# A change to a kernel

A Trainium2 kernel in raw Bass. Each change is traced through the code before it is run; then its result is given, and at the end why.

## The inputs

From the reference program:

~~~python
D_MODEL = 1024
BATCH = 1
SEQ = 512
DEPTH = 1
DEC_BATCH = 8
DEC_SEQ = 16
PAST_LEN = 512
CHUNK = 64
D_CONV = 1024
CONV_W = 3
N_RET_HEADS = 4
RET_DK = 256
RET_DV = 512
D_RET_QK = N_RET_HEADS * RET_DK
D_RET_V = N_RET_HEADS * RET_DV
D_FF = 2816
ROPE_BASE = 10000.0
LN_EPS = 1e-5
GN_EPS = 1e-6
ALPHA = (2 * DEPTH) ** 0.25
BETA = (8 * DEPTH) ** -0.25
SPLITS = (D_CONV, D_CONV, D_CONV, D_RET_QK, D_RET_QK, D_RET_V, D_RET_V, D_MODEL, D_MODEL)
D_IN = sum(SPLITS)
kernel_name = "hybrid_shortconv_retention_macaron_deepnorm_step"
_drawn_inputs = setup_inputs
def setup_inputs(seed: int = 0) -> dict:
    key = jax.random.key(seed)
    ks = jax.random.split(key, 24)
    f32 = jnp.float32
    def nrm(k, shape, scale):
        return jax.random.normal(k, shape, f32) * scale
    def gain(k):
        return 1.0 + nrm(k, (DEPTH, D_MODEL), 0.02)
    def bias(k):
        return nrm(k, (DEPTH, D_MODEL), 0.02)
    col_scale = jnp.concatenate([
        jnp.full((n,), BETA if i in (2, 5) else 1.0, f32) for i, n in enumerate(SPLITS)])
    return {
        "x_prompt": nrm(ks[0], (BATCH, SEQ, D_MODEL), 1.0),
        "x_sample": nrm(ks[1], (DEC_BATCH, DEC_SEQ, D_MODEL), 1.0),
        "cache_conv": nrm(ks[2], (DEPTH, DEC_BATCH, CONV_W - 1, D_CONV), 1.0),
        "state_ret": nrm(ks[3], (DEPTH, DEC_BATCH, N_RET_HEADS, RET_DK, RET_DV), 1.0),
        "ln1_g": gain(ks[4]),
        "ln1_b": bias(ks[5]),
        "ffn1_w_up": nrm(ks[6], (DEPTH, D_MODEL, 2 * D_FF), D_MODEL ** -0.5),
        "ffn1_w_down": nrm(ks[7], (DEPTH, D_FF, D_MODEL), BETA * D_FF ** -0.5),
        "w_in": nrm(ks[8], (DEPTH, D_MODEL, D_IN), D_MODEL ** -0.5) * col_scale,
        "conv_w": nrm(ks[9], (DEPTH, CONV_W, D_CONV), CONV_W ** -0.5),
        "w_conv_br": nrm(ks[10], (DEPTH, D_CONV, D_MODEL), BETA * D_CONV ** -0.5),
        "w_ret_br": nrm(ks[11], (DEPTH, D_RET_V, D_MODEL), BETA * D_RET_V ** -0.5),
        "w_out": nrm(ks[12], (DEPTH, D_MODEL, D_MODEL), BETA * D_MODEL ** -0.5),
        "ln2_g": gain(ks[13]),
        "ln2_b": bias(ks[14]),
        "ffn2_w_up": nrm(ks[15], (DEPTH, D_MODEL, 2 * D_FF), D_MODEL ** -0.5),
        "ffn2_w_down": nrm(ks[16], (DEPTH, D_FF, D_MODEL), BETA * D_FF ** -0.5),
        "ln3_g": gain(ks[17]),
        "ln3_b": bias(ks[18]),
    }
def setup_inputs(seed=0):
    import zlib
    import numpy as np
    out = dict(_drawn_inputs(seed))
    spreads = {}
    factors = {'ln2_g': 2.717, 'ln2_b': 2.836, 'ln3_g': 2.875, 'ln3_b': 2.903}
    for name, (base, spread) in spreads.items():
        noise = np.random.default_rng([zlib.crc32(name.encode()), seed]).standard_normal(out[name].shape)
        drawn = base * np.exp(spread * noise) if base else spread * noise
        out[name] = __import__('jax').numpy.asarray(drawn.astype(out[name].dtype))
    for name, factor in factors.items():
        out[name] = (out[name] * factor).astype(out[name].dtype)
    return out
~~~

## The kernel

This version passes the check below. Parts that the changes do not touch are left out, as marked.

~~~python
from contextlib import ExitStack
import concourse.bass as bass
import numpy as np
from concourse import mybir
D = 1024
NP, NS_, TS = 512, 8, 16
NT = NP + NS_ * TS
TT = NT // 128
PT = NP // 128
HALF = NT // 2
KT = D // 128
D_FF = 2816
FT = D_FF // 128
PAIRS = 10
GROUPS = (2, 4, 4, 4, 4, 4)
# ... lines 16 to 20 left out
EARLY = 3
FIRST_UNITS = 3
FIRST_HI = 4
# ... lines 24 to 30 stand in the diff
FFN_CHUNKS = 4 + FT
QUADS = 2 * PAIRS
NQRAW = 2
# ... lines 34 to 52 stand in the diff
QUAD_COUNT = (QUADS, len(PROJECTIONS), QUADS)
QUAD_START = (0, QUADS, QUADS + len(PROJECTIONS))
QUAD_GROUP = (4, len(PROJECTIONS), 4)
PROJ = QUAD_START[1]
PROJ_BANKS = 2 * 4 + 3 * QUADS + 2 * TT * len(GROUPS) + 2 * TT + 2 * 4
HEADS_BANKS = PROJ_BANKS + 3 * len(PROJECTIONS) + 1 + 2 * 2 + 2 * KT
def stage_of(n):
    return sum(n >= at for at in QUAD_START[1:])
# ... lines 61 to 70 left out
def swishes(q):
    return sum(is_swish(p) for p in range(q))
# ... lines 73 to 76 left out
def spills(q, parity):
    return sum(is_spilled(p) for p in range(parity, q, 2))
def gates_made(q):
    return 4 + sum(is_gate(p) for p in range(q + 1))
# ... lines 81 to 83 left out
    def __init__(self, at=0):
        self.at = at
# ... lines 86 to 89 left out
    def add(self, k=1):
        self.at += k
# ... lines 92 to 128 left out
def chained(n, product):
    stage = stage_of(n)
    return 4 * QUAD_START[stage] + LINK[stage][local(n), product] + 1
def operand(n, what):
    stage = stage_of(n)
# ... lines 134 to 142 left out
def build_layer(nc, a):
# ... lines 144 to 146 left out
    with ctx:
        def sb(name, shape, dt=f32):
            return ctx.enter_context(nc.sbuf_tensor(name, shape, dt))
        def sem(name):
            return ctx.enter_context(nc.semaphore(name))
        z = sb("z", [128, TT, D])
        xh_at = (nc.sbuf_base + 31) // 32 * 32
        xh = sb("xh", [128, KT, NT], f32r)
        xl_at = (nc.sbuf_base + 31) // 32 * 32
        xl = sb("xl", [128, KT, NT], f32r)
        assert xl_at == xh_at + 4 * KT * NT
        raw_at = (nc.sbuf_base + 31) // 32 * 32
        raw = sb("raw", [128, NSPL, D])
        wl = nc.alloc_sbuf_tensor_at("wl", [128, NSPL, D], f32r, offset=raw_at)
        wh = sb("wh", [128, NSPL, D], f32r)
# ... lines 162 to 174 left out
        class Region:
            def __init__(self, at=slab):
                self.at = at
            def take(self, name, shape, dt=f32):
                at = self.at
                self.at += -(-4 * int(np.prod(shape[1:])) // 32) * 32
                assert self.at <= end, (name, self.at, end)
                return nc.alloc_sbuf_tensor_at(name, shape, dt, offset=at)
            def level_with(self, other_at):
                self.at += (other_at - self.at) % LEVEL
# ... lines 185 to 217 left out
        om = Region(og_at)
        ogh, ogl = om.take("ogh", [128, 4, NT], f32r), om.take("ogl", [128, 4, NT], f32r)
        qx = hm.take("qx", [128, 2, 144])
        gate_r = Region(xh_at).take("gate_r", [128, KT, NT])
        mix = Region(xl_at).take("mix", [128, KT, NT])
# ... lines 223 to 225 left out
        kd, on5 = Region(hm.at).take("kd", [128, TT, DK]), hm.take("on5", [128, DV])
# ... lines 227 to 232 left out
        ogt = Region(hm.at).take("ogt", [128, 1280])
        sc = hm.take("sc", [128, 1424])
        rot = Region(rot_at).take("rot", [128, 2, NT])
        on = Region(hm.at).take("on", [128, 5, DV])
        qkr = Region(hm.at)
# ... lines 238 to 240 left out
        rope = Region(hm.at).take("rope", [128, 2, NT])
        sk = Region(og_at)
        k4 = [sk.take(n, [128, DK], f32r) for n in ("k4h", "k4l")]
        sv = Region(hm.at + 2 * 4 * NT)
        v4 = [sv.take(n, [128, DV], f32r) for n in ("v4h", "v4l")]
        sg = hm.take("sg", [128, 4, NT])
        z_kept = Region(sums_at).take("z_kept", [128, TT, D])
        y = Region(sums_at).take("y", [128, TT, D])
        squares = t32[:, :, 0:D]
        cm = Region(sums_at)
# ... lines 251 to 262 stand in the diff
            return wh[:, s, :] if s < NSPL else wh_x[s - NSPL][:, :]
# ... lines 264 to 276 stand in the diff
        quad_hi, quad_ready = sem("quad_hi"), sem("quad_ready")
        chain_full, chain_copied = sem("chain_full"), sem("chain_copied")
        y_full = sem("y_full")
        c22_made, quad_summed = sem("c22_made"), sem("quad_summed")
        sig_made, h_summed, h_hi = sem("sig_made"), sem("h_summed"), sem("h_hi")
        t_summed, t_hi, t_ready = sem("t_summed"), sem("t_hi"), sem("t_ready")
        chunk_used = sem("chunk_used")
# ... lines 284 to 302 left out
        z_ready = sem("z_ready")
# ... lines 304 to 317 left out
        def cols(k, w, of):
            return of[:, k * w:(k + 1) * w]
# ... lines 320 to 337 left out
        def pair(b):
            return ps[:, b:b + 2, 0:HALF]
# ... lines 340 to 343 left out
        def gated_parts(n):
            dp, pt = (n // 2, n % 2) if n < 4 else (n - 4, None)
            dvs = slice(2 * dp, 2 * dp + 2)
            if n < 4:
                def part(t):
                    return t[:, dvs, 256 * pt:256 * pt + 256].rearrange("p k (t r) -> p t k r", t=2)
                tmp = ogt[:, 512 * pt:512 * pt + 512].rearrange("p (t k r) -> p t k r", t=2, k=2)
                return part(ogh), part(ogl), tmp, part(sg)
            at = 1024 if n == 4 else 0
            return (ogh[:, dvs, NP:NT], ogl[:, dvs, NP:NT],
                    ogt[:, at:at + 256].rearrange("p (k r) -> p k r", k=2), sg[:, dvs, NP:NT])
        U_V, U_K, U_SC, U_O0, U_OP, U_G, U_T = 0, 5, 10, 14, 15, 19, 21
# ... lines 356 to 366 stand in the diff
            def load(n):
# ... lines 368 to 387 stand in the diff
                if n == QUAD_START[stage] + QUAD_COUNT[stage] + (NQRAW if stage == 0 else 0):
                    return
                for part, what in ((0, S3), (1, A22)):
                    slot = 2 * (n % NQRAW) + part
                    if n >= NQRAW:
                        sync.wait_ge(quad_ready, operand(n - NQRAW, what))
                    sync.dma_start(qraw[:, slot, :], a["quads"][2 * n + part]).then_inc(quad_loaded[slot], 16)
                qk.add()
            def load_x(n):
                half, ks = X_PIECES[n]
                c, f = slice(half * HALF, (half + 1) * HALF), slice(ks[0], ks[-1] + 1)
                sync.dma_start(xin[:, f, c], a["x_T"][:, f, c]).then_inc(x_in[n], 16)
            def ffn(k):
                if k == 0:
                    load_x(0)
                load(1)
# ... lines 404 to 407 left out
                load(2)
                if k == 1:
                    sync.wait_ge(merged_ready, KT)
                    for slot in range(4):
                        sync.wait_ge(state_out[slot], 32 * H)
                load_quad(2 * k)
# ... lines 414 to 425 stand in the diff
                what, j = PROJECTIONS[q]
                if is_gate(q):
                    sync.wait_ge(gate_made, gates_made(q))
                    at = 2 * int(what[2])
                    dst = a["gate_c" if what[1] == "c" else "gate_r"][:, at:at + 2, :]
                elif is_swish(q):
# ... lines 432 to 434 left out
                           a["swish"][h0:h1 + 1, :, m0, :].rearrange("h p c -> p h c"))
                else:
                    sync.wait_ge(psum_free, PROJ_BANKS + 3 * (q + 1))
# ... lines 438 to 448 stand in the diff
                sync.dma_start(a["gate_c"][:, 0:2, :], yr[:, 0:2, :]).then_inc(gates_saved, 16)
                sync.dma_start(a["gate_r"][:, 0:2, :], yr[:, 2:4, :]).then_inc(gates_saved, 16)
# ... lines 451 to 453 left out
                load(2)
# ... lines 455 to 462 left out
                load(KT - 3)
            def head_loads(i):
                load(HEAD_CHUNKS - 2)
# ... lines 466 to 473 left out
            for i in range(H - 1):
                head_loads(i)
                load(2)
# ... lines 477 to 480 left out
            for n in range(KT // 2):
                ms = slice(2 * n, 2 * n + 2)
                sync.dma_start(gate_r[:, ms, :], a["gate_r"][:, ms, :]).then_inc(gate_r_in[n], 16)
                sync.dma_start(mix[:, ms, :], a["mix"][:, ms, :]).then_inc(mix_in[n], 16)
                if n in (0, 2):
                    load(1)
            load(KT)
# ... lines 488 to 490 left out
            for half in range(2):
                sync.wait_ge(y_done, 2 + half)
                sync.dma_start(cols(half, 512, y_rows(TT - 1)), cols(half, 512, y[:, TT - 1, :])).then_inc(y_out, 16)
            assert (ck.at, qk.at) == (CHUNKS, sum(QUAD_COUNT))
        @block.gpsimd
        def _(pool):
            ck, hk, qk = Count(FIRST_HI), Count(FIRST_HI), Count()
            def high(n):
# ... lines 499 to 540 stand in the diff
                if n == QUAD_START[stage] + QUAD_COUNT[stage]:
                    return
                c0, c1 = 2 * (n % NQRAW), 2 * (n % NQRAW) + 1
# ... lines 544 to 550 left out
                    pool.wait_ge(quad_ready, operand(n - 1, S3))
                pool.tensor_tensor(qs[:, 2, :], qraw[:, c0, 0:512], qraw[:, c0, 512:1024],
                                   ALU.add).then_inc(pool_sums, 1)
# ... lines 554 to 588 stand in the diff
                    sums(1)
                    low()
                for _ in range(len(PROJECTIONS) - 5):
# ... lines 592 to 594 left out
            for _ in range(KT - 1 + H * HEAD_CHUNKS + KT - 1):
                high(ck(2))
                low()
            low()
# ... lines 599 to 604 left out
        def _(pe):
            ck, bk, hr, zr, hd, kc = (Count() for _ in range(6))
            owed = [False]
            def mm(out, lhs, rhs, start, stop, adds=False):
                ins = nc.tensor.matmul(out, lhs, rhs, start=start, stop=stop, skip_group_check=adds)
                if owed[0]:
                    owed[0] = False
                    ins.then_inc(chunk_used, 1)
# ... lines 613 to 623 left out
            def chunk():
                s = slot_of(ck.at)
                ck.add()
                if ck() > FIRST_HI:
                    pe.wait_ge(chunk_split, ck(-FIRST_HI))
                elif ck() > 1:
                    pe.wait_ge(first_low, ck(1))
                return s
            def idle_products(n, b):
                for _ in range(n):
                    mm(ps[:, b, 0:HALF], ones[:, 0:128], ones[:, :], True, True)
            def unit(w_of, x_hi, x_lo, kts, x_wait=None):
                b = bank(2)
                for half in range(2):
                    c = slice(half * HALF, (half + 1) * HALF)
                    for k in range(kts):
                        if x_wait:
                            x_wait(half, k)
                        last = mm3(ps[:, (b + half) % 8, 0:HALF], w_of(k), (x_hi[:, k, c], x_lo[:, k, c]),
                                   k == 0, k == kts - 1)
                    last.then_inc(psum_full, 1)
            def by_halves(own, w_ofs, x, kts, before_half, chunk_each=False, before_unit=None,
                          before_k=None):
                for half in range(2):
                    before_half(half)
                    c = slice(half * HALF, (half + 1) * HALF)
                    for u, w_of in enumerate(w_ofs):
                        if before_unit:
                            before_unit(half, u)
                        for k in range(kts):
                            if before_k:
                                before_k(half, u, k)
                            last = mm3(ps[:, (own + 2 * u) % 8 + half, 0:HALF], w_of(k),
                                       (x[0][:, k, c], x[1][:, k, c]), k == 0, k == kts - 1)
# ... lines 658 to 673 stand in the diff
                owed[0] = True
            def natural(n_chunks, l_hi, l_lo, before=None, led=None):
                b0 = bk.at - LEAD if led is not None else bk.at
                def product(s, k, t):
                    if k == 0:
                        bank()
                    tok, kk = slice(t * 128, (t + 1) * 128), k % 2
                    last = mm3(ps[:, (b0 + t) % 8, :], (l_hi[:, k, tok], l_lo[:, k, tok]),
                               (cols(kk, 512, w_hi(s)), cols(kk, 512, w_lo(s))),
# ... lines 683 to 685 left out
                for c in range(n_chunks):
                    leads = led is not None and c == 0
                    s = led if leads else chunk()
                    for kk in range(2):
                        if before and not leads:
                            before(2 * c + kk)
                        for t in range(LEAD if leads else 0, TT):
                            product(s, 2 * c + kk, t)
# ... lines 694 to 707 stand in the diff
                    for kk in range(2):
                        pe.wait_ge(merged_ready, 2 * c + kk + 1)
                        for t in range(TT):
                            product(s, 0, 2 * c + kk, t)
                    owed[0] = True
                pe.wait_ge(merged_ready, KT)
                parts = []
                for half, c in [(0, KT // 2 - 1)] + [(1, c) for c in range(KT // 2)]:
                    parts.append((chunk(), half, c))
# ... lines 717 to 723 stand in the diff
                    owed[0] = True
# ... lines 725 to 738 stand in the diff
                        product(led, 0, kk, t)
                owed[0] = by_tile
                parts = [] if by_tile else [(led, 0, 0)]
                for n, (half, k0) in enumerate(((1, 0), (0, 2), (1, 2))):
                    parts.append((chunk(), half, k0))
                    if n:
                        pe.wait_ge(h_ready, h0 + 4)
                    for t in range(EARLY):
                        for kk in range(2):
                            product(parts[-1][0], half, k0 + kk, t)
                if by_tile:
                    for t in range(EARLY, TT):
                        for s, half, k0 in parts:
# ... lines 752 to 758 stand in the diff
                        owed[0] = True
                bk.add(2 * TT - LEAD)
            def first_down():
                slots, b0 = [], bk.at
                def product(n, t, k):
                    tok = slice(t * 128, (t + 1) * 128)
                    last = mm3(ps[:, (b0 + n * TT + t) % 8, :], (hh[:, k, tok], hl[:, k, tok]),
                               (cols(k, 512, w_hi(slots[n])), cols(k, 512, w_lo(slots[n]))), k == 0, k == 1)
# ... lines 767 to 769 left out
                for k in range(2):
                    pe.wait_ge(h_ready, hr(k + 1))
                    for n, t in wide:
                        if k == 0:
                            if t == 0:
                                slots.append(chunk())
                            bank()
                        product(n, t, k)
                        if k == 1 and (n, t) == (0, TT - 1):
                            owed[0] = True
# ... lines 780 to 783 left out
                owed[0] = True
            def lead_down():
                pe.wait_ge(h_ready, hr(2))
                s = chunk()
                for t in range(LEAD):
                    b, tok = bank(), slice(t * 128, (t + 1) * 128)
                    for kk in range(2):
                        mm3(ps[:, b, :], (hh[:, kk, tok], hl[:, kk, tok]),
# ... lines 792 to 809 left out
            def quad(n):
# ... lines 811 to 814 left out
                if local(n) == 0:
                    pe.wait_ge(t_ready, 4 * stage_of(n) + 4)
# ... lines 817 to 827 left out
                elif stage_of(n) == 1:
                    unit_of_chunk()
# ... lines 830 to 838 left out
            def x_piece(half, k):
                for n, (h, ks) in enumerate(X_PIECES):
# ... lines 841 to 844 left out
            def ffn(first):
                if not first:
                    first_units()
                if first:
# ... lines 849 to 858 stand in the diff
                    if g:
                        for q in range(4):
                            led = quad(n)
# ... lines 862 to 865 left out
                    elif g < len(GROUPS) - 1:
# ... lines 867 to 869 left out
                    else:
                        last_down(led, h0, not first)
                    hr.add(tiles)
            def to_T(pieces):
                kept = zr.at // TT * 2 * TT
                for t, q in pieces:
                    b = bank()
                    if q == 0:
                        zr.add()
                        pe.wait_ge(z_ready, zr())
                    for k in range(4):
                        last = nc.tensor.transpose(cols(k, 128, ps[:, transposed_bank(b, t, q), :]),
                                                   cols(4 * q + k, 128, z[:, t, :]), ident[:, :])
                        if owed[0]:
                            owed[0] = False
                            last.then_inc(chunk_used, 1)
# ... lines 886 to 893 left out
            def first_units():
                own, kept = bk.at, (zr.at - EARLY) * 2
                slots = []
# ... lines 897 to 921 left out
            def transposed(srcs, done=True):
                b = bank()
                for k, src in enumerate(srcs):
                    last = nc.tensor.transpose(cols(k, 128, ps[:, b, :]), src, ident[:, :])
                    if owed[0]:
                        owed[0] = False
                        last.then_inc(chunk_used, 1)
# ... lines 929 to 956 left out
            def head(i):
# ... lines 958 to 986 left out
                for dp in range(2):
                    for t in range(0, PT, 2):
                        transposed([cols(2 * dp + k, 128, on[:, 1 + t + n, :]) for n in range(2) for k in range(2)])
                cross(1, i)
                assert bk.at - u0 == U_SP
                for d in range(2):
                    b = bank()
                    c = slice(d * 128, (d + 1) * 128)
# ... lines 995 to 998 left out
                assert bk.at - u0 == U_T5
                pe.wait_ge(psum_free, u0 + U_O1 + 1)
                for dp in range(2):
                    transposed([cols(2 * dp + k, 128, o) for k in range(2) for o in (on[:, 0, :], on5[:, :])])
                assert bk.at - u0 == U_S1A
                state_products(1, (0, 1))
                assert bk.at - u0 == U_OUT
                for m in range(4):
                    s = chunk()
                    w_ofs = [lambda k, u=u: (cols(2 * k + u, 128, w_hi(s)), cols(2 * k + u, 128, w_lo(s)))
# ... lines 1009 to 1012 left out
                    else:
                        for w_of in w_ofs:
                            unit(w_of, ogh, ogl, 4)
                    owed[0] = True
                    if m == 0:
                        state_products(1, (2, 3))
# ... lines 1019 to 1025 stand in the diff
                unit_of_chunk()
                unit_of_chunk(zh, zl, lambda half, k: pe.wait_ge(conv_ready, k + 1))
                for _ in range(KT - 1):
                    unit_of_chunk(zh, zl)
# ... lines 1030 to 1033 left out
            assert bk.at == HEADS_BANKS
# ... lines 1035 to 1039 left out
            assert ck.at == CHUNKS
        @block.scalar
        def _(act):
            bk, root, ad, sn, hi, kept = (Count() for _ in range(6))
# ... lines 1044 to 1054 left out
            def ln_load(k):
                act.dma_start(lng[:, :], a[f"ln{k}_g"].to_broadcast([128, D])).then_inc(ln_in, 16)
                act.dma_start(lnb[:, :], a[f"ln{k}_b"].to_broadcast([128, D])).then_inc(ln_in, 16)
# ... lines 1058 to 1068 left out
            def chain_copy(n, product, out, **kw):
                act.wait_ge(chain_full, chained(n, product))
                copy(out, ps[:, roles[n][0], 0:HALF], **kw).then_inc(chain_copied, 1)
# ... lines 1072 to 1076 left out
            def x_hi_parts(stage):
                for j, t in enumerate((0, 2, 1, 3)):
                    act.wait_ge(t_summed, 4 * stage + j + 1)
# ... lines 1080 to 1176 left out
            def to_T(pieces):
                copied = []
                for t, q in pieces:
                    b = transposed_bank(full(), t, q)
                    part = slice(4 * q, 4 * q + 4), slice(t * 128, (t + 1) * 128)
# ... lines 1182 to 1184 left out
                for part, x in copied:
                    kept.add()
                    act.wait_ge(x_low, kept())
                    copy(xin[:, part[0], part[1]], x).then_inc(x_kept, 1)
# ... lines 1189 to 1192 left out
            def first_hi_part(c, part=slice(0, D)):
                act.wait_ge(raw_loaded[c % NSPL], 16 * (c // NSPL + 1))
                copy(wh[:, c % NSPL, part], raw[:, c % NSPL, part]).then_inc(first_hi, 1)
# ... lines 1196 to 1205 left out
            act.wait_ge(chunk_split, FFN_CHUNKS - FIRST_HI)
# ... lines 1207 to 1254 left out
            def merge_hi(ms):
                for m in ms:
                    act.wait_ge(merged_sum, m + 1)
                    copy(xh[:, m, :], yr[:, m, :]).then_inc(merged_hi, 1)
# ... lines 1259 to 1273 left out
            def head(i):
# ... lines 1275 to 1311 left out
                def gated_hi(n):
                    act.wait_ge(psum_free, bk(1))
                    hi, _, tmp, _ = gated_parts(n)
# ... lines 1315 to 1352 left out
            act.wait_ge(z_ready, 2 * TT)
# ... lines 1354 to 1380 left out
        def _(dve):
# ... lines 1382 to 1398 left out
            def split(hi, lo, x):
                step(V.tensor_copy(hi, x))
                after()
                return tt(lo, x, hi.bitcast(f32), ALU.subtract)
            def quad_lo_part(n, what):
                lo.add()
                assert lo.at == operand(n, what)
                dve.wait_ge(quad_hi, lo())
                tt(quad_slot(wql, what), quad_source(n, what), quad_slot(wqh, what).bitcast(f32),
                   ALU.subtract).then_inc(quad_ready, 1)
# ... lines 1409 to 1418 left out
            def x_sums(stage):
                dve.wait_ge(psum_free, bk())
                b11, b12 = xin[:, 0:4, 0:HALF], xin[:, 0:4, HALF:NT]
                b21, b22 = xin[:, 4:8, 0:HALF], xin[:, 4:8, HALF:NT]
                n1, n2, t3, t4 = (four(t32[:, j, :]) for j in range(4))
# ... lines 1424 to 1429 stand in the diff
                dve.wait_ge(t_summed, t0 + 3)
                V.scalar_tensor_tensor(out=t4, in0=n2, scalar=-1.0, in1=b21, op0=ALU.mult,
                                       op1=ALU.subtract).then_inc(t_summed, 1)
            def x_lo_parts(stage, js=range(4)):
                dve.wait_ge(t_summed, 4 * stage + 4)
                for j, t in list(enumerate((0, 2, 1, 3)))[js[0]:js[-1] + 1]:
                    dve.wait_ge(t_hi, 4 * stage + j + 1)
                    tt(tl[:, t, :], t32[:, t, :], th[:, t, :].bitcast(f32), ALU.subtract).then_inc(t_ready, 1)
            def plain_tile(u):
# ... lines 1439 to 1448 left out
                tt(hl[:, u, :], h32[:, :], hh[:, u, :].bitcast(f32), ALU.subtract).then_inc(h_ready, 1)
            def h_lo_part(n):
# ... lines 1451 to 1454 left out
                tt(by_tile(hl[:, at:at + 2, :]), quad_tile(1), by_tile(h.bitcast(f32)),
                   ALU.subtract).then_inc(h_ready, 2)
# ... lines 1457 to 1470 left out
            def conv_sample(j):
                def seqs(v, m):
                    return tile(v, m)[:, NP:NT].rearrange("p (s r) -> p s r", s=NS_)
                parts = [(seqs(ccbuf, m), seqs(cy, m), cache[:, 2 * j + m, :, :], 2 * j + m) for m in range(2)]
# ... lines 1475 to 1511 left out
            def quad(n):
# ... lines 1513 to 1536 left out
                tt(c[:, 3, :], pu[:, n % 2, 2, :], ps[:, w, 0:HALF], ALU.subtract).then_inc(c22_made, 1)
# ... lines 1538 to 1546 left out
                tt(c[:, 0:2, :], pu[:, n % 2, 0:2, :], ps[:, y:y + 2, 0:HALF], ALU.add).then_inc(psum_free, banks_of(n))
# ... lines 1548 to 1578 left out
            def projections():
# ... lines 1580 to 1596 left out
                for k in range(KT):
                    dve.wait_ge(conv_hi, k + 1)
                    tt(zl[:, k, :], yr[:, k, :], zh[:, k, :].bitcast(f32), ALU.subtract).then_inc(conv_ready, 1)
# ... lines 1600 to 1683 left out
            def scale_and_shift(tiles):
                for t in tiles:
# ... lines 1686 to 1688 left out
                    V.scalar_tensor_tensor(out=z[:, t, :], in0=z[:, t, :], scalar=rt[:, 2, t:t + 1],
                                           in1=lnb[:, :], op0=ALU.mult, op1=ALU.add).then_inc(z_ready, 1)
# ... lines 1691 to 1773 left out
            def to_T(pieces):
                for t, q in pieces:
                    b = transposed_bank(full(), t, q)
                    act_result()
                    part = slice(4 * q, 4 * q + 4), slice(t * 128, (t + 1) * 128)
                    tt(xl[:, part[0], part[1]], ps[:, b, :].rearrange("p (a b) -> p a b", a=4),
                       xh[:, part[0], part[1]].bitcast(f32), ALU.subtract).then_inc(x_low, 1)
            def first_low_part(c, made, part=slice(0, D)):
                dve.wait_ge(first_hi, made)
                tt(wl[:, c % NSPL, part], raw[:, c % NSPL, part], wh[:, c % NSPL, part].bitcast(f32),
                   ALU.subtract).then_inc(first_low, 1)
            V.memset(ones[:, :].bitcast(f32), 1.0).then_inc(ones_made, 1)
            for n, (half, ks) in enumerate(X_PIECES):
                c, f = slice(half * HALF, (half + 1) * HALF), slice(ks[0], ks[-1] + 1)
                act_result()
                tt(xl[:, f, c], xin[:, f, c], xh[:, f, c].bitcast(f32), ALU.subtract).then_inc(x_ready, 1)
# ... lines 1790 to 1799 left out
            def normalise(b, c, out):
                V.tensor_scalar(out, ps[:, b, :], mv[:, c, 0:1], rt[:, 2, c:c + 1],
                                ALU.subtract, ALU.mult).then_inc(psum_free, 1)
# ... lines 1803 to 1815 left out
            def gated_lo(n):
                act_result()
                hi, lo, tmp, _ = gated_parts(n)
                step(tt(lo, tmp, hi.bitcast(f32), ALU.subtract))
            def head(i):
# ... lines 1821 to 1825 left out
                for t in range(TT):
                    b = full()
                    act_result(1 if t < PT else 2)
                    hi, lo = (vh[:, t, :], vl[:, t, :]) if t < PT else (v4[0][:, :], v4[1][:, :])
                    tt(lo, ps[:, b, :], hi.bitcast(f32), ALU.subtract).then_inc(psum_free, 1)
# ... lines 1831 to 1853 left out
                for t in (PT, *range(PT)):
                    hi, lo = (knh[:, t, :], knl[:, t, :]) if t < PT else (k4[0][:, :], k4[1][:, :])
# ... lines 1856 to 1872 left out
                for half in range(2):
                    act_result()
                    s, b = cols(half, HALF, sg[:, SWISH_TILES, :]), full()
                    tt(s, ps[:, b, 0:HALF], s, ALU.mult).then_inc(psum_free, 1)
# ... lines 1877 to 1933 left out
                def merge_lo(m):
                    dve.wait_ge(merged_hi, m + 1)
                    tt(xl[:, m, :], yr[:, m, :], xh[:, m, :].bitcast(f32), ALU.subtract).then_inc(merged_ready, 1)
# ... lines 1937 to 1989 left out
    half = DK // 2
# ... lines 1991 to 2037 left out
    for first, units in (("gc", (0, 1)), ("gr", (0, 1, 6, 7))):
# ... lines 2039 to 2047 left out
    for half in range(2):
# ... lines 2049 to 2096 left out
~~~

## The check

Each version is built for the chip and then run in the instruction-level simulator with its race detector on. The run must end, and the outputs must be finite and agree with the reference within bounds. A version can fail by a data race, a semaphore race, a deadlock, NaN or inf, wrong values, a read of memory that it has not written, or a refusal by the build. The simulator fills memory that was never written with NaN and refuses most reads of bytes that still belong to an earlier tile.

## Change 1, to the kernel above

~~~diff
--- before.py
+++ after.py
@@ -24,7 +24,7 @@
 IDLE_START, IDLE_UNITS = 24, 8
 LEVEL = 512
 ADDED = 2
-LATE_AT = (FIRST_UNITS - 1, 5)
+LATE_AT = (FIRST_UNITS - 1, 7)
 LEAD = 1
 X_PIECES = [(half, range(k, k + 2)) for half in range(2) for k in range(0, KT, 2)]
 NSPL = 3
@@ -34,19 +34,34 @@
 HEAD_CHUNKS = 9
 SWISH_TILES = 3
 GATE_UNITS = 6
-SPLIT_AT = 3
 CHUNKS = 2 * FFN_CHUNKS + GATE_UNITS + KT + H * HEAD_CHUNKS + KT
 HEAD_BANKS = 62
-SPLIT = (FFN_CHUNKS + SPLIT_AT, CHUNKS - FFN_CHUNKS + SPLIT_AT)
-EXTRA = (FFN_CHUNKS - 1, CHUNKS - FFN_CHUNKS - 2, CHUNKS - FFN_CHUNKS - 1)
-EXTRA_SLOT = dict(zip(EXTRA, (NSPL, NSPL, NSPL + 1)))
-RING = [c for c in range(CHUNKS) if c not in EXTRA]
-def turn(c):
-    return RING.index(c)
+SECOND, LAST = FFN_CHUNKS, CHUNKS - FFN_CHUNKS
+DOWN_PARTS, OUT_PARTS = 4, KT // 2 + 1
+DOWN_LATE, OUT_LATE = (2, 0, 1, 3), (1, 0, 3, 4, 2)
+EXTRA_SLOT = {SECOND - DOWN_PARTS + 2: NSPL, SECOND: NSPL,
+              LAST - OUT_PARTS + 1: NSPL, LAST - OUT_PARTS + 2: NSPL + 1, LAST: NSPL}
+FIRST_IN_DEAD = (SECOND - DOWN_PARTS + 2, LAST - OUT_PARTS + 1, LAST - OUT_PARTS + 2)
+def slots():
+    ring, out = 0, []
+    for c in range(CHUNKS):
+        out.append(EXTRA_SLOT[c] if c in EXTRA_SLOT else ring % NSPL)
+        ring += c not in EXTRA_SLOT
+    return out
+def release_order():
+    return ([c for c in range(SECOND - DOWN_PARTS)] + [SECOND - DOWN_PARTS + n for n in DOWN_LATE] +
+            [c for c in range(SECOND, LAST - OUT_PARTS)] + [LAST - OUT_PARTS + n for n in OUT_LATE] +
+            [c for c in range(LAST, CHUNKS)])
+SLOTS, RELEASES = slots(), release_order()
+def released(c):
+    return RELEASES.index(c) + 1
 def slot_of(c):
-    return EXTRA_SLOT[c] if c in EXTRA else turn(c) % NSPL
+    return SLOTS[c]
 def used_before(c):
-    return RING[turn(c) - NSPL] + 1 if turn(c) >= NSPL else 0
+    earlier = [e for e in range(c) if SLOTS[e] == SLOTS[c]]
+    return released(earlier[-1]) if earlier else 0
+def loads_of_slot(c, start=0):
+    return sum(SLOTS[e] == SLOTS[c] for e in range(start, c + 1))
 PROJECTIONS = [(what, j) for j, more in enumerate((("s0", "s1", "gc1"), ("s2", "s3", "gr1"), ("s4", "gc2", "gr2"),
                                                  ("s5", "gc3")))
                for what in ("cc", "ch", "q", "k") + more + ("cb",)]
@@ -251,12 +266,12 @@
         zh, zl = cm.take("zh", [128, KT, NT], f32r), cm.take("zl", [128, KT, NT], f32r)
         xt = Region(sums_at + 4 * 16 * HALF)
         xt.level_with(xh_at)
+        t_at = [xt.at + 16 * HALF * n for n in range(4)]
         raw_x, wl_x, wh_x = [], [], []
-        for n in range(2):
-            raw_x_at = xt.at
-            raw_x.append(xt.take(f"raw_x{n}", [128, D]))
-            wl_x.append(Region(raw_x_at).take(f"wl_x{n}", [128, D], f32r))
-            wh_x.append(xt.take(f"wh_x{n}", [128, D], f32r))
+        for n, (raw_at, hi_at) in enumerate(((t_at[3], t_at[1]), (t_at[0], t_at[2]))):
+            raw_x.append(Region(raw_at).take(f"raw_x{n}", [128, D]))
+            wl_x.append(Region(raw_at).take(f"wl_x{n}", [128, D], f32r))
+            wh_x.append(Region(hi_at).take(f"wh_x{n}", [128, D], f32r))
         def w_raw(s):
             return raw[:, s, :] if s < NSPL else raw_x[s - NSPL][:, :]
         def w_hi(s):
@@ -264,13 +279,9 @@
         def w_lo(s):
             return wl[:, s, :] if s < NSPL else wl_x[s - NSPL][:, :]
         ps = ctx.enter_context(nc.psum_tensor("ps", [128, 8, 512], f32))
-        raw_loaded = [sem(f"raw_loaded{i}") for i in range(NSPL)]
-        hi_loaded = [sem(f"hi_loaded{i}") for i in range(NSPL)]
-        raw_extra, hi_extra = ([sem(f"{name}_extra{n}") for n in range(len(EXTRA))] for name in ("raw", "hi"))
+        raw_loaded = [sem(f"raw_loaded{i}") for i in range(NSPL + 2)]
+        hi_loaded = [sem(f"hi_loaded{i}") for i in range(NSPL + 2)]
         chunk_split = sem("chunk_split")
-        raw_half, hi_half, low_half = ([sem(f"{name}_half{n}") for n in range(len(SPLIT))]
-                                       for name in ("raw", "hi", "low"))
-        halves = slice(0, D // 2), slice(D // 2, D)
         first_hi, first_low = sem("first_hi"), sem("first_low")
         quad_loaded = [sem(f"quad_loaded{i}") for i in range(2 * NQRAW)]
         pool_sums, dve_sums = sem("pool_sums"), sem("dve_sums")
@@ -356,11 +367,13 @@
         U_O1, U_SP, U_T5, U_S1A, U_OUT, U_S1B, U_S0 = 25, 26, 28, 30, 34, 38, 54
         assert U_S0 == U_S1B + 4 + 2 * KT - 4
         assert U_S0 + 8 == HEAD_BANKS
-        def extra_free(engine, c):
-            if c == EXTRA[0]:
+        def slot_free(engine, c):
+            if c == FIRST_IN_DEAD[0]:
                 engine.wait_ge(chain_full, chained(QUADS - 1, P4))
-            else:
+            elif c in FIRST_IN_DEAD:
                 engine.wait_ge(psum_full, HEADS_BANKS + H * HEAD_BANKS)
+            elif used_before(c):
+                engine.wait_ge(chunk_used, used_before(c))
         @block.sync
         def _(sync):
             ck, qk = Count(), Count()
@@ -368,20 +381,8 @@
                 for _ in range(n):
                     c = ck.at
                     r = slot_of(c)
-                    if c in EXTRA:
-                        extra_free(sync, c)
-                        sync.dma_start(w_raw(r), a["weights"][c]).then_inc(raw_extra[EXTRA.index(c)], 16)
-                        ck.add()
-                        continue
-                    if used_before(c):
-                        sync.wait_ge(chunk_used, used_before(c))
-                    if c in SPLIT:
-                        sync.dma_start(raw[:, r, halves[0]], a["weights"][c][:, halves[0]]
-                                       ).then_inc(raw_half[SPLIT.index(c)], 16)
-                        sync.dma_start(raw[:, r, halves[1]], a["weights"][c][:, halves[1]]
-                                       ).then_inc(raw_loaded[r], 16)
-                    else:
-                        sync.dma_start(raw[:, r, :], a["weights"][c]).then_inc(raw_loaded[r], 16)
+                    slot_free(sync, c)
+                    sync.dma_start(w_raw(r), a["weights"][c]).then_inc(raw_loaded[r], 16)
                     ck.add()
             def load_quad(stage):
                 n = qk.at
@@ -414,12 +415,14 @@
                 load_quad(2 * k)
                 load(3)
                 for g in range(1, len(GROUPS)):
+                    into_dead = (k, g) == (0, len(GROUPS) - 1)
                     load(2)
                     load_quad(2 * k)
-                    load(1)
+                    if not into_dead:
+                        load(1)
                     for _ in range(3):
                         load_quad(2 * k)
-                    load(1)
+                    load(2 if into_dead else 1)
             def spill(q):
                 if not is_spilled(q):
                     return
@@ -438,11 +441,11 @@
                     dst = a["qk"][j, "qk".index(what)]
                 sync.dma_start(dst, tiles_of(ctp[q % 2])).then_inc(spilled[q % 2], 16)
             def projections():
-                load(3)
+                load(4)
                 for t0, t1 in ((0, EARLY), (EARLY, TT)):
                     sync.wait_ge(z_ready, t1)
                     sync.dma_start(a["z_scratch"][:, t0:t1, :], z[:, t0:t1, :]).then_inc(z_saved, 16)
-                load(3)
+                load(2)
                 load_quad(1)
                 load(1)
                 sync.wait_ge(gate_made, 4)
@@ -499,42 +502,16 @@
                 while hk.at < min(n, CHUNKS):
                     c = hk.at
                     r = slot_of(c)
-                    if c in EXTRA:
-                        extra_free(pool, c)
-                        pool.dma_start(w_hi(r), a["weights"][c]).then_inc(hi_extra[EXTRA.index(c)], 16)
-                        hk.add()
-                        continue
-                    if used_before(c):
-                        pool.wait_ge(chunk_used, used_before(c))
-                    if c in SPLIT:
-                        pool.dma_start(wh[:, r, halves[0]], a["weights"][c][:, halves[0]]
-                                       ).then_inc(hi_half[SPLIT.index(c)], 16)
-                        pool.dma_start(wh[:, r, halves[1]], a["weights"][c][:, halves[1]]
-                                       ).then_inc(hi_loaded[r], 16)
-                    else:
-                        pool.dma_start(wh[:, r, :], a["weights"][c]).then_inc(hi_loaded[r], 16)
+                    slot_free(pool, c)
+                    pool.dma_start(w_hi(r), a["weights"][c]).then_inc(hi_loaded[r], 16)
                     hk.add()
             def low():
                 c = ck.at
                 high(c + 1)
                 r = slot_of(c)
-                part = slice(0, D)
-                if c in EXTRA:
-                    pool.wait_ge(raw_extra[EXTRA.index(c)], 16)
-                    pool.wait_ge(hi_extra[EXTRA.index(c)], 16)
-                    pool.tensor_tensor(w_lo(r), w_raw(r), w_hi(r).bitcast(f32), ALU.subtract).then_inc(chunk_split, 1)
-                    ck.add()
-                    return
-                if c in SPLIT:
-                    n, part = SPLIT.index(c), halves[1]
-                    pool.wait_ge(raw_half[n], 16)
-                    pool.wait_ge(hi_half[n], 16)
-                    pool.tensor_tensor(wl[:, r, halves[0]], raw[:, r, halves[0]], wh[:, r, halves[0]].bitcast(f32),
-                                       ALU.subtract).then_inc(low_half[n], 1)
-                pool.wait_ge(raw_loaded[r], 16 * (turn(c) // NSPL + 1))
-                pool.wait_ge(hi_loaded[r], 16 * (turn(c) // NSPL + 1 - len(range(r, FIRST_HI, NSPL))))
-                pool.tensor_tensor(wl[:, r, part], raw[:, r, part], wh[:, r, part].bitcast(f32),
-                                   ALU.subtract).then_inc(chunk_split, 1)
+                pool.wait_ge(raw_loaded[r], 16 * loads_of_slot(c))
+                pool.wait_ge(hi_loaded[r], 16 * loads_of_slot(c, FIRST_HI))
+                pool.tensor_tensor(w_lo(r), w_raw(r), w_hi(r).bitcast(f32), ALU.subtract).then_inc(chunk_split, 1)
                 ck.add()
             def sums(stage):
                 n = qk.at
@@ -554,35 +531,41 @@
                 qk.add()
             def ffn(k):
                 if k == 1:
-                    high(ck(3))
+                    high(ck(4))
                     pool.wait_ge(z_ready, TT + EARLY)
                     low()
                     low()
                     low()
                 sums(2 * k)
                 if k == 1:
-                    high(ck(2))
+                    pool.wait_ge(z_ready, 2 * TT)
                     low()
                 high(ck(2))
                 low()
+                if k == 1:
+                    pool.wait_ge(t_ready, 4 * 2 + 1)
                 low()
                 sums(2 * k)
                 for g in range(1, len(GROUPS)):
-                    high(ck(3))
+                    into_dead = (k, g) == (0, len(GROUPS) - 1)
+                    high(ck(2 if into_dead else 3))
                     for part in range(3):
                         sums(2 * k)
                         if (g, part) == (len(GROUPS) - 1, 2):
                             pool.wait_ge(c22_made, QUAD_START[2 * k] + QUADS - 1)
+                        if into_dead and part == 2:
+                            high(ck(2))
                         low()
                     sums(2 * k)
                     low()
             def projections():
                 sums(1)
-                high(ck(3))
+                high(ck(4))
                 pool.wait_ge(z_ready, EARLY)
                 low()
                 low()
                 low()
+                pool.wait_ge(z_ready, TT)
                 low()
                 sums(1)
                 for _ in range(3):
@@ -658,16 +641,6 @@
                         if half == 1:
                             last.then_inc(psum_full, 2)
                             owed[0] = chunk_each
-            def unit_of_halves():
-                s, n = slot_of(ck.at), SPLIT.index(ck.at)
-                ck.add()
-                def half_wait(half, k):
-                    if (half, k) == (0, 0):
-                        pe.wait_ge(low_half[n], 1)
-                    if (half, k) == (0, KT // 2):
-                        pe.wait_ge(chunk_split, ck(-FIRST_HI))
-                unit(lambda k: (cols(k, 128, w_hi(s)), cols(k, 128, w_lo(s))), xh, xl, KT, half_wait)
-                owed[0] = True
             def unit_of_chunk(x_hi=xh, x_lo=xl, x_wait=None):
                 s = chunk()
                 unit(lambda k: (cols(k, 128, w_hi(s)), cols(k, 128, w_lo(s))), x_hi, x_lo, KT, x_wait)
@@ -694,14 +667,16 @@
                     owed[0] = True
             def out_products():
                 b0 = bk.at
+                done = {}
                 def product(s, half, k, t):
                     at = last_bank(t, half)
-                    if k == 0:
+                    n = done[t, half] = done.get((t, half), 0) + 1
+                    if n == 1:
                         pe.wait_ge(psum_free, b0 + at - 7)
                     tok, kk = slice(t * 128, (t + 1) * 128), k % 2
                     last = mm3(ps[:, (b0 + at) % 8, :], (xh[:, k, tok], xl[:, k, tok]),
-                               (cols(kk, 512, w_hi(s)), cols(kk, 512, w_lo(s))), k == 0, k == KT - 1)
-                    if k == KT - 1:
+                               (cols(kk, 512, w_hi(s)), cols(kk, 512, w_lo(s))), n == 1, n == KT)
+                    if n == KT:
                         last.then_inc(psum_full, 1)
                 for c in range(KT // 2 - 1):
                     s = chunk()
@@ -717,7 +692,8 @@
                     for t in range(EARLY):
                         for kk in range(2):
                             product(parts[-1][0], half, 2 * c + kk, t)
-                for s, half, c in parts:
+                assert len(parts) == OUT_PARTS
+                for s, half, c in [parts[n] for n in OUT_LATE]:
                     for t in range(EARLY, TT):
                         for kk in range(2):
                             product(s, half, 2 * c + kk, t)
@@ -725,14 +701,16 @@
                 bk.add(2 * TT)
             def last_down(led, h0, by_tile):
                 b0 = bk.at - LEAD
+                done = {(t, 0): 2 for t in range(LEAD)}
                 def product(s, half, k, t):
                     at = last_bank(t, half)
-                    if k == 0 and (half or t >= LEAD):
+                    n = done[t, half] = done.get((t, half), 0) + 1
+                    if n == 1:
                         pe.wait_ge(psum_free, b0 + at - 7)
                     tok, kk = slice(t * 128, (t + 1) * 128), k % 2
                     last = mm3(ps[:, (b0 + at) % 8, :], (hh[:, k, tok], hl[:, k, tok]),
-                               (cols(kk, 512, w_hi(s)), cols(kk, 512, w_lo(s))), k == 0, k == 3)
-                    if k == 3:
+                               (cols(kk, 512, w_hi(s)), cols(kk, 512, w_lo(s))), n == 1, n == 4)
+                    if n == 4:
                         last.then_inc(psum_full, 1)
                 for kk in range(2):
                     for t in range(LEAD, TT if by_tile else EARLY):
@@ -752,7 +730,8 @@
                             for kk in range(2):
                                 product(s, half, k0 + kk, t)
                 else:
-                    for s, half, k0 in parts:
+                    assert len(parts) == DOWN_PARTS
+                    for s, half, k0 in [parts[n] for n in DOWN_LATE]:
                         for t in range(EARLY, TT):
                             for kk in range(2):
                                 product(s, half, k0 + kk, t)
@@ -849,10 +828,7 @@
                     pe.wait_ge(ones_made, 1)
                     idle_products(IDLE_START, 0)
                 for u in range(0 if first else FIRST_UNITS, 4):
-                    if first:
-                        unit_of_chunk(x_wait=x_piece if u == 0 else None)
-                    else:
-                        unit_of_halves()
+                    unit_of_chunk(x_wait=x_piece if first and u == 0 else None)
                 n = 0 if first else QUAD_START[2]
                 for g, tiles in enumerate(GROUPS):
                     led = None
@@ -1019,7 +995,7 @@
                 state_products(0, range(4))
             def projections():
                 first_units()
-                unit_of_halves()
+                unit_of_chunk()
                 assert bk.at == PROJ_BANKS
                 for q in range(len(PROJECTIONS)):
                     quad(PROJ + q)
@@ -1424,6 +1400,8 @@
                 t0 = 4 * stage
                 tt(n1, b11, b12, ALU.subtract).then_inc(t_summed, 1)
                 tt(t3, b22, b12, ALU.subtract).then_inc(t_summed, 1)
+                if stage:
+                    dve.wait_ge(chunk_used, released((SECOND, LAST)[stage - 1]))
                 dve.wait_ge(t_summed, t0 + 1)
                 V.scalar_tensor_tensor(out=n2, in0=n1, scalar=-1.0, in1=b22, op0=ALU.mult,
                                        op1=ALU.subtract).then_inc(t_summed, 1)
~~~

### Trace

**Step 1. Hunks in order.**
- `LATE_AT` (2,5) → (2,7).
- `SPLIT`, `EXTRA`, `RING`, `turn` go. `SLOTS`, `RELEASES`, `released`, `loads_of_slot` arrive; `EXTRA_SLOT` and `used_before` are redefined.
- `raw_x/wl_x/wh_x` move onto four 5120-byte steps `t_at`.
- Extra and half semaphores go; `raw_loaded`, `hi_loaded` get 5 entries.
- `extra_free` → `slot_free`; sync `load`, and load counts in `ffn` and `projections`.
- Pool `high`, `low`, and their order and waits.
- PE: `unit_of_halves` removed; `out_products` and `last_down` get `done` counts and permuted late order.
- DVE `x_sums`: new `chunk_used` wait.

**Step 2. Numbers.** `FFN_CHUNKS`=26, `CHUNKS`=52+6+8+36+8=110, `SECOND`=26, `LAST`=84. `EXTRA_SLOT`={24:3, 26:3, 80:3, 81:4, 84:3}. Ring: 0..23 use c%3; 25→0, 27→1, 28→2, 29→0, 79→2, 82→0, 83→1, 85→2, 86→0, 87→1.

**Step 3. Does PE release in `RELEASES` order?** First `last_down` holds parts 22 (0,0), 23 (1,0), 24 (0,2), 25 (1,2). With `owed[0] = by_tile` false, nothing is owed in the early phase. The late order (2,0,1,3) releases 24, 22, 23, 25, so counts 23, 24, 25, 26. `out_products` uses 76..83, with parts 79..83; (1,0,3,4,2) gives 80, 79, 82, 83, 81, counts 80..84. The second `last_down` is `by_tile`, and its order is natural. Both match the table.

**Step 4. Slot waits.** 25 waits 22 (chunk 21); 26 waits 23 (chunk 24); 27 waits 24 (22); 28 waits 25 (23); 29 waits 26 (25); 30 waits 28 (27). Later 82 waits 78 (77), 83 waits 79 (78), 84 waits 80 (80), 85 waits 81 (79), 86 waits 82, 87 waits 83, 88 waits 86 (85). Each increment rides the first matmul or transpose after the chunk's last product, and the Trainium skill's TensorE page says matmuls complete in program order. No slot is overwritten early.

**Step 5. Load counts.** Slot 3: 24→16, 26→32, 80→48, 84→64. Slot 4: 81→16. For slots 0..2 the `FIRST_HI` start omits chunks 0..3 from `hi_loaded`, as the old `len(range(r, FIRST_HI, NSPL))` did. Two loads in flight on one semaphore? Load 26 waits for 24's release, which follows pool's wait through `chunk_split`; full counts are awaited.

**Step 6. PSUM starts and stops.** `last_down`, t=3, half 0: part 24 gives n=1,2 with start at n=1; led 22 gives n=3,4 with stop. For t=0 `done` starts at 2, matching the two lead products. t=1,2: led n=1,2, then chunk 24 n=3,4. Half 1: 23 n=1,2, 25 n=3,4. Completions stay (0..2,0), (0..2,1), (3,0), (4,0), (3,1), (4,1). `out_products`: late half 1 starts from chunk 80, half 0 ends in 79 at n=8, half 1 ends in 81 at n=8; the completion order is the same as before. `last_bank` is left out.

**Step 7. Could the earlier start of late half 1 deadlock on `psum_free`?** The wait is `b0 + at - 7`, at most `b0+2` for at=9. Six early completions already stand, so it can be met. In the `by_tile` case led covers all t first, then each half runs n to 4.

**Step 8. Sync, first FFN.** Six loads, then four groups of four, reach 22. Group 5: 22, 23, four `load_quad`, then 24, 25. Chunk 24 waits for P4 of quad 19. Quads 20 and 21 wait on operands of 18 and 19, and neither needs chunk 24. Total 26.

**Step 9. Pool, first FFN.** Group 5 starts at 22; `high(ck(2))` fetches 22, 23. Sums calls before it: 2+16=18, so part 0 makes quad 18, part 1 quad 19, and part 2 returns at once. Then `c22_made` 19 and `high` of 24, 25. Does waiting on P4 of quad 19 stop its own sums? No, they are already issued, and the lead product needs only chunk 22, split in part 0.

**Step 10. Projections.** Sync `load(4)` ends at 29, needing count 26: the next PE transpose or matmul, gated by `z_ready` of an early tile. The z save comes after it and does not feed that increment in printed lines. Then 2+1, still seven loads. Pool splits 26, 27, 28 before waiting for `z_ready` TT; PE needs 29 only after `first_units`. `chunk_split` order stays natural.

**Step 11. Second FFN.** Sync loads 84, 85, 86 against counts 80..82 before the quads; pool fetches to 87 (83). Low 84..86 precede the wait for 2*TT; 87, 88 follow. Before 89 pool waits `t_ready` 9. Could that depend on chunk 89? `x_sums` needs the transposed x and release 85 of chunk 84, given by `first_units`. DVE draining the first down products before `x_sums` or before the first part of `x_lo_parts` would close a cycle; that DVE order is left out, and no printed dependence requires it.

**Step 12. Out phase.** Pool at c=79 fetches 80, waiting on the heads' `psum_full`; heads use chunks up to 75. At 82 it fetches 83, count 79, fired by chunk 79's first early matmul, whose low part is done. No cycle.

**Step 13. Memory of slots 3 and 4.** Slot 3: raw/low at `t_at[3]`, high at `t_at[1]`. Slot 4: `t_at[0]`, `t_at[2]`. Step 5120, size 4096: disjoint, aligned. Even a levelling shift up to 511 keeps each inside a 5120-byte block. The span ends at 19456 against 16384 before; the block of four sums is 20480. The exact placement of `th`, `tl`, `t32` is left out.

**Step 14. Does chunk 26, living into the next stage, meet the sums?** `n1` and `t3` are blocks 0 and 2, which slot 3 does not use. Then `dve.wait_ge(chunk_used, released((SECOND, LAST)[stage - 1]))` requires 27 or 85 before `n2` (block 1) and `t4` (block 3). ACT's high parts take 0, 2, 1, 3 behind `t_summed`, so the same wait covers them; `tl` waits for all four. Slot 4's chunk 81 is finished before the LN output that stage 2 reads, through the last `psum_full`.

**Step 15. `squares = t32[:, :, 0:D]`.** Would layer-norm scratch hit chunk 24 or 26? The old kernel kept chunk 25, and later 82 and 83, in this area during the early norm, which speaks against sharing but does not prove it for blocks 1 and 3. The users are left out.

**Step 16. Remaining.** `LATE_AT` k=7 is inside 8 and still in half 0, before tiles 3, 4 are needed. Removed half waits went with the half loads; `unit_of_chunk` waits on the full split. Pool operands stay in SBUF. The shadowed `raw_at` is reassigned after `wl` was placed.

**Step 17. Weighing.** No printed line gives a fault. The riskiest access is chunk 26 or 84 in the sums' blocks, closed by the new DVE wait. Residual risk is a race with scratch in unseen lines, then a cycle through `t_ready`. The forecast is a pass.

Verdict before the run: it passes the check (chance of passing: 77 in 100).

### Result

The version passed the check.

## Why change 1 passed

A near version deadlocked:

~~~text
DeadlockException: Deadlock detected!
simulate(): machine quiescent with 5 timeline(s) still parked — deadlock:
  Core 0: DVE waits for PL, PL waits for PE, PE waits for DVE.
  Core 0: DVE is stuck at I-17314 (EventSemaphore, just before kernel.py:1369): pool_sums (Sem117) is 36 and must be >= 37. PL I-935 (TensorTensor, kernel.py:523) would add 1, but comes 2 instructions after I-931, where PL is stuck; 105 more instructions would add to it.
  Core 0: PL is stuck at I-931 (DMACopy, kernel.py:504): chain_full (Sem121) is 71 and must be >= 80. PE I-4262 (Matmult, kernel.py:587) would add 1, but comes 12 instructions after I-4250, where PE is stuck; 212 more instructions would add to it.
[cut]
~~~

From that version to this one:

~~~diff
--- before.py
+++ after.py
@@ -416,10 +416,12 @@
                 load(3)
                 for g in range(1, len(GROUPS)):
+                    into_dead = (k, g) == (0, len(GROUPS) - 1)
                     load(2)
                     load_quad(2 * k)
-                    load(1)
+                    if not into_dead:
+                        load(1)
                     for _ in range(3):
                         load_quad(2 * k)
-                    load(1)
+                    load(2 if into_dead else 1)
             def spill(q):
                 if not is_spilled(q):
@@ -546,9 +548,12 @@
                 sums(2 * k)
                 for g in range(1, len(GROUPS)):
-                    high(ck(3))
+                    into_dead = (k, g) == (0, len(GROUPS) - 1)
+                    high(ck(2 if into_dead else 3))
                     for part in range(3):
                         sums(2 * k)
                         if (g, part) == (len(GROUPS) - 1, 2):
                             pool.wait_ge(c22_made, QUAD_START[2 * k] + QUADS - 1)
+                        if into_dead and part == 2:
+                            high(ck(2))
                         low()
                     sums(2 * k)
~~~

The easiest place to break is the last group of the first FFN. Chunk 24 now lands in dead sums memory, so `slot_free` makes its loads wait for `chained(QUADS - 1, P4)`, the end of quad 19. In the near version Pool ran `high(ck(3))` there with `ck.at` 22, so it reached chunk 24 before calling `sums` for quads 18 and 19.

The message matches. PL is stuck at I-931, a DMACopy, with `chain_full` at 71 and 80 needed. DVE waits for `pool_sums` 37 at 36, and the increment is PL's own I-935, two instructions later. PE waits for DVE, so the ring closes.

Here `high(ck(2 if into_dead else 3))` fetches only 22 and 23. Parts 0 and 1 issue the sums of 18 and 19, and `high(ck(2))` fetches 24 and 25 only in part 2.

Sync had the same fault. Its `load(1)` for chunk 24 stood before the `load_quad` of quad 19. `if not into_dead:` and `load(2 if into_dead else 1)` move it behind all four. Repairing Pool alone was not run.

The rule comes from the code and the message: an in-order queue must issue what a wait depends on before that wait.

On a chip. No chip run of this version is shown, and a pass in the simulator leaves that open.

The trace in hindsight. The forecast was right. Step 9 decided it: at `ck.at` 22 `high(ck(2))` stops at chunk 23, the sums of quads 18 and 19 precede the fetch of 24, and "they are already issued" is exactly what the near version lacked. Step 8 closes the sync side in the same way. 

Step 11 rested on left-out DVE lines, step 15 on the left-out users of `squares`, steps 13 and 14 on the unprinted placement of `t32`, `th` and `tl`, and step 16 on the unseen use of `LATE_AT`. The pass settles, for the simulated run, the doubts about a cycle through `t_ready` and about scratch sharing the blocks of chunks 24 and 26. The final ranking named the sums blocks as the riskiest access, although the near run failed at the fetch order of step 9.

To carry over. When a prefetch into reused memory gains a wait on the end of a computation, check on every queue that issues it that all the loads and sums this computation still needs from that queue come before the wait.
